# A change to a kernel

A Trainium2 kernel in raw Bass. Each change is traced through the code before it is run; then its result is given, and at the end why.

## The inputs

From the reference program:

~~~python
D_MODEL = 1024
BATCH = 1
SEQ = 256
DEPTH = 1
PLE_DIM = 256
N_DIFF_HEADS = 8
DIFF_HEAD_DIM = 64
DIFF_V_DIM = 2 * DIFF_HEAD_DIM
N_RET_HEADS = 4
RET_KEY_DIM = 128
RET_VAL_DIM = 2 * RET_KEY_DIM
D_FF = 4 * D_MODEL
Q_BLOCK = 128
RET_CHUNK = 128
EPS = 1e-6
DIFF_QK_W = N_DIFF_HEADS * 2 * DIFF_HEAD_DIM
DIFF_V_W = N_DIFF_HEADS * DIFF_V_DIM
RET_QK_W = N_RET_HEADS * RET_KEY_DIM
RET_V_W = N_RET_HEADS * RET_VAL_DIM
IN_SPLITS = (DIFF_QK_W, DIFF_QK_W, DIFF_V_W,
             RET_QK_W, RET_QK_W, RET_V_W, RET_V_W,
             D_MODEL, D_MODEL)
D_IN = sum(IN_SPLITS)
D_MIX = D_MODEL
MLA_HEADS = 8
MLA_NOPE = 64
MLA_ROPE = 32
MLA_V = 64
MLA_Q_RANK = 384
MLA_KV_RANK = 256
ROPE_BASE = 10000.0
MOBA_HEADS = 8
MOBA_HEAD_DIM = 64
MOBA_BLOCK = 256
MOBA_TOPK = 3
D_FF_2 = 2816
FFN_RES = 0.5
NEG_INF = -1e30
IN_SPLITS_2 = (MLA_Q_RANK, MLA_KV_RANK, MLA_ROPE,
             MOBA_HEADS * MOBA_HEAD_DIM, MOBA_HEADS * MOBA_HEAD_DIM, MOBA_HEADS * MOBA_HEAD_DIM)
def setup_inputs(seed=0):
    out = dict(first_inputs(seed))
    for name, value in second_inputs(seed + 1).items():
        if name != "x":
            out[name + "_2"] = value
    return out
def setup_inputs(seed=0):
    import zlib
    import numpy as np
    out = dict(_drawn_inputs(seed))
    spreads = {}
    factors = {'g_mix': 2.747,
     'lam_k1': 4.012,
     'lam_q2': 4.191,
     'g_diff_sub': 6.138,
     'g_ret_sub': 8.0,
     'g_mlp': 3.106,
     'g_ple': 200.0,
     'ffn1_norm_2': 6.52,
     'mix_norm_2': 6.453,
     'mla_q_norm_2': 8.0,
     'mla_kv_norm_2': 8.0,
     'ffn2_norm_2': 7.572,
     'final_norm_2': 20.45}
    for name, (base, spread) in spreads.items():
        noise = np.random.default_rng([zlib.crc32(name.encode()), seed]).standard_normal(out[name].shape)
        drawn = base * np.exp(spread * noise) if base else spread * noise
        out[name] = __import__('jax').numpy.asarray(drawn.astype(out[name].dtype))
    for name, factor in factors.items():
        out[name] = (out[name] * factor).astype(out[name].dtype)
    return out
~~~

## The kernel

This version passes the check below. Parts that the changes do not touch are left out, as marked.

~~~python
import math
from contextlib import ExitStack
import numpy as np
import concourse.bass as bass
from concourse import mybir
P = 128
D, TB, SEQ = 1024, 2, 256
KT = D // P
EPS = 1e-6
BIG = 1e30
RAW_SLOTS, HI_SLOTS = 6, 4
UNIT = 2048
HALF = 512
# ... lines 14 to 18 left out
DFF = 4096
LAM_INIT = 0.8 - 0.6 * math.exp(-0.3 * 0)
IN_CB = 16
FF2 = 2816
SUB = 256
LAST = ((0, HALF), (HALF, HALF + SUB), (HALF + SUB, D))
# ... lines 25 to 30 left out
U0, _n = {}, 0
for _name, _count in UNITS:
    U0[_name] = _n
# ... lines 34 to 54 left out
def work_batches():
    order = [("mix", 0, 0), ("mix", 1, 0), ("mix", 0, 1), ("mix", 1, 1)]
    for k in range(IN_CB):
        if k == 1:
            order += [("qk", 0, tb) for tb in range(TB)]
        if 6 <= k < 14:
            order += [("a", k - 6), ("v", k - 6)]
        if k == IN_CB - 1:
            order += [("ya", 0, 0)]
        if 12 <= k:
            order += [("rv", k - 12)]
    order += [("ya", 0, 1)]
    order += [("ya", 1, h) for h in range(2)]
    order += [("yr", tb, h) for tb in range(TB) for h in range(2)]
    order += [("m", tb, h) for tb in range(TB) for h in range(2)]
    order += [("mlp", tb, h) for tb in range(TB) for h in range(2)]
# ... lines 71 to 77 stand in the diff
        for j in range(BH // 2):
# ... lines 79 to 85 stand in the diff
    for k in range(6, IN_CB):
        if k - 5 < DH:
            order += [("d", k - 5, 0), ("d", k - 5, 1)]
        if 11 <= k < 15:
            order += [("r", k - 11)]
    order += [("b", h) for h in range(BH)] + [("l", h) for h in range(MH)]
    return {name: n for n, name in enumerate(order)}
# ... lines 93 to 95 left out
X_SUM = {"mlp": "out", "ple": "ff", "ffn1": "pg", "mix2": "f1", "ffn2": "o2"}
X_HALF = {name: TB * n for n, name in enumerate(X_SUM)}
COLUMN = {"mix": 0, "mlp": 32, "ple": 40, "ffn1": 48, "mid": 56, "mix2": 64, "ffn2": 72, "yr": 80}
BLOCKS = 4
SOFT = {("d", h, c): 2 * h + c for h in range(DH) for c in range(2)}
SOFT.update({("b", h): 2 * DH + h for h in range(BH)})
SOFT.update({("l", h): 2 * DH + BH + h for h in range(MH)})
SPLIT, LOW, _n, _m = {}, {}, 0, 0
for _name in WB:
    if _name[0] in COLUMN:
        SPLIT[_name], LOW[_name] = _n, _m
        _n, _m = _n + BLOCKS, _m + BLOCKS - 1
# ... lines 108 to 113 stand in the diff
def rows(cb):
    return 2 * sum(t < cb for t in TALL)
def alibi(h):
    return 2.0 ** (-8.0 * (h + 1) / 8)
def two_blocks(nc, x_d, p_d, g_mix, w_in, lam_q1, lam_k1, lam_q2, lam_k2, g_diff, g_ret, w_bd, w_br, w_out,
               g_mlp, w_ff1, w_ff2, g_ple, w_pg, w_pl, g_fin1, pos_d, g_ffn1, w_g1, w_u1, w_d1, g_mix2,
# ... lines 120 to 153 left out
    hB = [sb(f"hB_{s}", [P, KT, SEQ], f32r) for s in ("hi", "lo")]
# ... lines 155 to 166 left out
    def lay(start, *parts):
        out = []
        for name, shape, *dt in parts:
            out.append(sb(name, shape, dt[0] if dt else f32, start))
            start += -(-4 * int(np.prod(shape[1:])) // 32) * 32
        assert start <= nc.sbuf_usable_end, (name, start)
        return out
    qaT, kaT, va, qrT, krT, vr, gr, ga, yr, sT0, sT1 = lay(
        arena, ("qaT", [P, DH, SEQ]), ("kaT", [P, DH, SEQ]), ("va", [P, TB, D]), ("qrT", [P, RH, SEQ]),
        ("krT", [P, RH, SEQ]), ("vr", [P, TB, D]), ("gr", [P, TB, D]), ("ga", [P, TB, D]),
        ("yr", [P, TB, D]), ("sT0", [P, 384]), ("sT1", [P, 384]))
    (gg,) = lay(arena, ("gg", [P, TB, D]))
    qk_tm = lay(named["yr"], ("qk_tm0", [P, TB, HALF]), ("qk_tm1", [P, TB, HALF]))
    ones, diag, rs_row = lay(named["ga"] + 4 * HALF, ("ones", [P, P]), ("diag", [P, TB, P]), ("rs_row", [P, SEQ]))
    lam_v, lam_w = lay(named["ga"], ("lam_v", [P, 4, DHD]), ("lam_w", [P, 2, DHD]))
    L, aT0, aT1, bias0, bias1 = lay(named["hB_hi"], ("L", [P, 4, 384]), ("aT0", [P, 384]), ("aT1", [P, 384]),
                                    ("bias0", [P, 384]), ("bias1", [P, 384]))
    decay0, decay1 = lay(named["bias1"] + 4 * 384, ("decay0", [P, 384]), ("decay1", [P, 384]))
    aT, bias, decay, sT = [aT0, aT1], [bias0, bias1], [decay0, decay1], [sT0, sT1]
    fT0, fT1, act_r, act_f, pl_s, sg, pT0, pT1, p_sb, gain_mid, fE0, fE1 = lay(
        arena, ("fT_hi", [P, 4, SEQ], f32r), ("fT_lo", [P, 4, SEQ], f32r), ("act_r", [P, TB, HALF]),
        ("act_f", [P, TB, HALF]), ("pl_s", [P, TB, D]), ("sg", [P, TB, D]),
# ... lines 189 to 195 stand in the diff
        ("mkT", [P, 4, SEQ]), ("cq", [P, TB, QR]), ("ckv", [P, TB, KVR + ROPE]),
        ("q_tm", [P, TB, MH, MQ]), ("k_tm", [P, TB, MH, MQ]), ("v_tm", [P, TB, MH, MV]),
        ("qT", [MQ, MH, SEQ]), ("kT", [MQ, MH, SEQ]), ("pos_k", [P, SEQ]), ("posdist", [P, 384]),
        ("kr", [P, TB, ROPE]))
    (cT0,), (cT1,) = (lay(named[where], (name, [P, 5, SEQ], f32r)) for where, name in (("qT", "cT_hi"), ("kT", "cT_lo")))
    cT = [cT0, cT1]
    (yT,) = lay(named["src"], ("yT", [P, KT, SEQ]))
    (rope_t, rot_t) = lay(named["kr"] + 4 * TB * ROPE, ("rope_t", [P, TB, ROPE]), ("rot_t", [P, TB, MH, ROPE]))
    cos2, sin2, ang, turns_ = lay(named["rot_t"] + 4 * TB * MH * ROPE, ("cos2", [P, TB, ROPE]), ("sin2", [P, TB, ROPE]),
                                  ("ang", [P, TB, 16]), ("turns_", [P, TB, 16]))
    pos_ki, pos_qi, pos_q, freq = lay(named["turns_"] + 4 * TB * 16, ("pos_ki", [P, SEQ], i32), ("pos_qi", [P, TB], i32),
                                      ("pos_q", [P, TB]), ("freq", [P, 16]))
    (xg,) = lay(named["qT"], ("xg", [P, TB, D]))
    ctx = ExitStack()
    bank = [ctx.enter_context(nc.psum_tensor(f"bank{i}", [P, HALF], f32)) for i in range(8)]
    acc = lambda tb, c: bank[2 * tb + c]
    proj = lambda cb, tb: bank[2 * (cb % 2) + tb]
    up = lambda tb, i=1: bank[4 + tb if i else tb]
# ... lines 214 to 216 left out
    last_sum = lambda c0: bank[6] if c0 > HALF else acc(1, c0 // HALF)
    sems = {}
    def sem(name):
        sems[name] = ctx.enter_context(nc.semaphore(name))
        return sems[name]
# ... lines 222 to 227 left out
    lo_ready = sem("lo_ready")
    unit_used = sem("unit_used")
# ... lines 230 to 241 left out
    work_done = sem("work_done")
    work_out = [sem("work_out0"), sem("work_out1")]
    split_hi = sem("split_hi")
    proj_done, proj_out = sem("proj_done"), sem("proj_out")
    rows_out = sem("rows_out")
# ... lines 247 to 252 stand in the diff
    exp_ready = sem("exp_ready")
    comb_ready = sem("comb_ready")
    ysq, rsq = sem("ysq"), sem("rsq")
    ystd, rstd_r, cstd = sem("ystd"), sem("rstd_r"), sem("cstd")
    gates_ready = sem("gates_ready")
# ... lines 258 to 275 left out
    def _(sp):
        def load(u, pieces, turns=0):
            if u >= RAW_SLOTS:
                sp.wait_ge(unit_used, u - RAW_SLOTS + 1 + 12 * turns)
            for dst, w in pieces:
                sp.dma_start(dst, w).then_inc(raw_in[u % RAW_SLOTS], 16)
        def narrow(u, w, kt0, n, c0, cols, turns=0):
            view = unit_view(raw[u % RAW_SLOTS], n, cols)
            h = -(-n // 2)
            load(u, [(view[:, a:b, :], w[(kt0 + a) * P:(kt0 + b) * P, bass.ds(c0, cols)]
                      .rearrange("(t p) n -> p t n", p=P)) for a, b in ((0, h), (h, n))], turns)
        def wide(u, w, row0, turns=0):
            view = unit_view(raw[u % RAW_SLOTS], 2, D)
            load(u, [(view[:, j, :], w[bass.ds(row0 + j * P, P), :]) for j in range(2)], turns)
        def gate_up(u, w_g, w_u, kt0, c0, turns=0):
            view = unit_view(raw[u % RAW_SLOTS], 4, 2 * SUB)
            load(u, [(view[:, :, s * SUB:(s + 1) * SUB], w[kt0 * P:(kt0 + 4) * P, bass.ds(c0, SUB)]
                      .rearrange("(t p) n -> p t n", p=P)) for s, w in enumerate((w_g, w_u))], turns)
# ... lines 294 to 310 left out
        load_piece(5)
        for cb in range(IN_CB):
            for j in range(0 if cb else 2, 2):
                narrow(U0["in"] + 2 * cb + j, w_in, 4 * j, 4, cb * HALF, HALF)
        for name, w in (("bd", w_bd), ("br", w_br), ("out", w_out)):
# ... lines 316 to 351 stand in the diff
                narrow(U0["in2"] + 2 * n + j, w_in2, 4 * j, 4, c0, cols)
        for j in range(2):
            narrow(U0["uq"] + j, w_uq, 0, 3, j * QR, QR)
        wide(U0["ukv"], w_ukv, 0)
        for n, j in enumerate(O2_ROWS):
            wide(U0["o2"] + n, w_out2, 2 * j * P)
        gated(U0["f2"], w_g2, w_u2, w_d2)
# ... lines 359 to 363 left out
    def rows_of(name):
        kind, b = name[0], work(name)
        if kind == "p":
            return [t[:, :, :] for t in pT], b[:, :].rearrange("p (k t) -> p k t", t=SEQ)
        if kind == "ckv":
            return [t[:, 3:5, :] for t in cT], b[:, :].rearrange("p (k t) -> p k t", t=SEQ)
        if kind in ("ff", "f1", "f2"):
            tb, k0, n, pair = name[2], 0 if kind == "ff" else 2 * (name[1] % 2), 4 if kind == "ff" else 2, fT
        elif kind == "cq":
            tb, k0, n, pair = name[1], 0, 3, cT
        else:
            tb, k0, n, pair = name[1], 4 * name[2], 4, hB if kind in ("ya", "m", "ple") else hA
# ... lines 376 to 384 left out
    def _(pe):
# ... lines 386 to 391 left out
        def products(outs, h, kt0, n, tb, u, cols, first, last, du=0, t0=0, operand=None):
            if u > 1:
                pe.wait_ge(lo_ready, u + 1 + du)
            for t in range(t0, n):
# ... lines 396 to 399 left out
                elif u < 2:
                    pe.wait_ge(lo_ready, u + 1)
# ... lines 402 to 409 left out
        def turn(name, blocks, dw=0):
# ... lines 411 to 417 left out
        def turned(name, dw=0):
            n = WB[name]
            pe.wait_ge(work_out[n % 2], n // 2 + 1 + dw)
# ... lines 421 to 425 left out
        def turn_rows(name, buf, tb, halves=range(2)):
# ... lines 427 to 436 left out
        def narrow_block(out, name, u, tb, cols, middle=None):
            for j in range(2):
                mm = products([out], hA, 4 * j, 4, tb, u + j, cols, j == 0, j == 1, operand=name)
                if tb:
                    mm.then_inc(unit_used, 1)
                if middle and j == 0:
                    middle()
            return mm
        def scores(name, q, k, h):
# ... lines 446 to 449 left out
            pe.matmul(b[:, P:384], q[:, h, P:SEQ], k[:, h, :], start=True, stop=True).then_inc(score_done, 1)
# ... lines 451 to 487 left out
        def tall(cb, u):
            for j in range(2):
                pe.wait_ge(lo_ready, u + j + 1)
# ... lines 491 to 500 left out
                mm.then_inc(unit_used, 1)
# ... lines 502 to 507 left out
        def first_products(t0, t1):
            out = proj(0, 0)[:, :]
            for t in range(t0, t1):
# ... lines 511 to 522 left out
                else:
                    pe.wait_ge(lo_ready, 1)
# ... lines 525 to 533 left out
        for cb in range(IN_CB):
# ... lines 535 to 541 left out
            elif cb == 0:
# ... lines 543 to 555 left out
                products(sums[1], hA, 0, 4, 1, 0, HALF, False, False, t0=2, operand="mix").then_inc(unit_used, 1)
                products(sums[0], hA, 4, 4, 0, 1, HALF, False, True, operand="mix").then_inc(proj_done, 1)
                products(sums[1], hA, 4, 4, 1, 1, HALF, False, True, operand="mix").then_inc(unit_used, 1)
            else:
                for j in range(2):
# ... lines 561 to 566 left out
                    mm.then_inc(unit_used, 1)
# ... lines 568 to 599 left out
        def square_product(name, h, u0, operand, before=None, steps=()):
            steps = dict(steps)
            for tb in range(TB):
                acc_free(name, tb)
                for j in range(4):
# ... lines 605 to 609 left out
                    if tb:
                        mm.then_inc(unit_used, 1)
                    elif j == 3:
                        mm.then_inc(acc_done, 1)
                    if (tb, j) in steps:
                        steps[tb, j]()
# ... lines 616 to 619 left out
        square_product("bd", hB, U0["bd"], "ya",
                       steps={(0, 0): lambda: turn_rows("ya", src, 0, (1,)), (0, 1): lambda: src_turn("ya", 1),
                              (1, 1): lambda: yr_turn(0)})
        square_product("br", hA, U0["br"], "yr", steps={(0, 1): lambda: yr_turn(1), (1, 2): lambda: src_turn("m", 0)})
        square_product("out", hB, U0["out"], "m",
                       steps={(0, 2): lambda: src_turn("m", 1), (1, 2): lambda: src_turn("mlp", 0)})
        def ff_up0(u0, norm):
            out = [up(0, 0)[:, :]]
            products(out, hA, 0, 4, 0, u0, HALF, True, False, operand=norm)
            turn_rows(norm, x, 1, (0,))
            products(out, hA, 4, 2, 0, u0 + 1, HALF, False, False, operand=norm)
            turn_rows(norm, x, 1, (1,))
            products(out, hA, 4, 4, 0, u0 + 1, HALF, False, True, t0=2, operand=norm).then_inc(up_done, 1)
            narrow_block(up(1, 0)[:, :], norm, u0, 1, HALF)
        def ff_turn(name, i, done, cols, di=0, blocks=range(TB)):
# ... lines 635 to 657 stand in the diff
                        pe.wait_ge(up_out, 2 * (i - 1) + tb + 1)
                    mm = products([up(tb)[:, :]], hA, 4 * j, 4, tb, u + j, HALF, j == 0, j == 1)
                    if j and tb == 0:
                        mm.then_inc(up_done, 1)
                mm.then_inc(unit_used, 1)
        def relu_down(i, tb, j):
            pe.wait_ge(f_ready, i + 1)
            if i == j == 0:
                acc_free("ff", tb)
# ... lines 667 to 680 stand in the diff
                pe.wait_ge(pl_out, 1)
            turned(("p",))
            mm = products([bank[4 + c][:, :] for c in range(2)], pT, 0, 2, tb, U0["pl"], D, True, True)
            mm.then_inc(unit_used if tb else pl_done, 1)
        ple_product(0)
        for tb in range(TB):
            for j in range(2):
                mm = relu_down(last, tb, j)
                if tb:
                    mm.then_inc(unit_used, 1)
            if tb == 0:
                mm.then_inc(acc_done, 1)
        src_turn("ple", 0)
        ple_product(1)
        square_product("pg", hB, U0["pg"], "ple",
                       before=lambda tb: tb and pe.wait_ge(pl_out, 2),
                       steps={(0, 1): lambda: src_turn("ple", 1), (1, 1): lambda: src_turn("ffn1", 0)})
        def gated(name, norm, base):
# ... lines 699 to 744 stand in the diff
            if kind == "b":
                half = slice(h % 2 * BD, h % 2 * BD + BD)
                scores(("b", h), mqT[half], mkT[half], h // 2)
            else:
                scores(("l", h), qT, kT, h)
        def pair(kind, j, beside, between=None):
# ... lines 751 to 763 left out
            for h in (2 * j, 2 * j + 1):
                turned((kind + "a", h))
# ... lines 766 to 782 left out
        for n, (_, cols) in enumerate(IN2):
# ... lines 784 to 786 left out
            if n == 0:
                pe.wait_ge(acc_out, 2 * ACC["f1"] + 1)
                narrow_block(proj(cb, 0)[:, :], "mix2", u, 0, cols, lambda: src_turn("mix2", 1))\
                    .then_inc(proj_done, 1)
                pe.wait_ge(acc_out, 2 * ACC["f1"] + 2)
                narrow_block(proj(cb, 1)[:, :], "mix2", u, 1, cols)
            else:
                for j in range(2):
                    for tb in range(TB):
# ... lines 796 to 798 left out
                        if tb:
                            mm.then_inc(unit_used, 1)
                        if (n, j, tb) in between:
                            between[n, j, tb]()
        def queries(n):
            cb = CB_UQ + n
            pe.wait_ge(proj_out, copies(cb - 1))
            for tb in range(TB):
                turned(("cq", tb))
                mm = products([proj(cb, tb)[:, 0:QR]], cT, 0, 3, tb, U0["uq"] + n, QR, True, True)
                mm.then_inc(unit_used if tb else proj_done, 1)
        def keys_values(tb):
# ... lines 811 to 814 left out
            mm.then_inc(unit_used if tb else proj_done, 1)
# ... lines 816 to 833 left out
        def output(n, tb, t0=0, t1=2):
# ... lines 835 to 839 left out
        def output_step(n, tb):
            mm = output(n, tb)
            if tb:
                mm.then_inc(unit_used, 1)
        for tb in range(TB):
# ... lines 845 to 864 left out
        output(2, 1, t0=1).then_inc(unit_used, 1)
        output(3, 0).then_inc(acc_done, 1)
        output(3, 1, t1=1)
        src_turn("ffn2", 0)
        output(3, 1, t0=1).then_inc(unit_used, 1)
        gated("f2", "ffn2", DFF // HALF + FF2 // SUB)
    @block.scalar
    def _(act):
        def loads(u):
            return 32 * (u // RAW_SLOTS + (u % RAW_SLOTS > 1))
        def hi(u, turns=0):
            if u >= N_UNITS:
                return
            if u >= HI_SLOTS:
                act.wait_ge(unit_used, u - HI_SLOTS + 1 + 12 * turns)
            act.wait_ge(raw_in[u % RAW_SLOTS], loads(u) + 64 * turns)
            w = unit_width(u)
            act.activation(w_hi[u % HI_SLOTS][:, 0:w], raw[u % RAW_SLOTS][:, 0:w], ACT.Copy).then_inc(hi_ready, 1)
        def split(name, di=0):
            act.wait_ge(work_done, WB[name] + 1 + 2 * di)
            (dst, _), b = rows_of(name)
            if name[0] not in COLUMN:
                act.activation(dst, b, ACT.Copy).then_inc(split_hi, 1)
                return
            c0 = COLUMN[name[0]] + BLOCKS * name[2]
            act.wait_ge(g_ready, 1 if name[0] == "mix" else 2)
            for n in range(BLOCKS):
                act.activation(dst[:, n, :], b[:, n, :], ACT.Copy, scale=g_col[:, c0 + n:c0 + n + 1]).then_inc(split_hi, 1)
# ... lines 893 to 911 left out
        def proj_ready(cb, tb, last_unit):
            if tb == 0:
                act.wait_ge(proj_done, cb + 1)
            else:
                act.wait_ge(unit_used, last_unit + 1)
        def proj_copy(cb):
            dst = [(qk_tm[cb % 2], 0)] * 4 + [(va, 0), (va, HALF)] + [(qk_tm[cb % 2], 0)] * 2
            dst += [(b, c) for b in (vr, gr, ga, gg) for c in (0, HALF)]
            buf, c0 = dst[cb]
# ... lines 921 to 931 left out
        def weights_copy(name, h):
            n = WB[name, h]
            act.wait_ge(work_done, n + 1)
            act.activation(aT[h % 2][:, :], work((name, h))[:, 0:384], ACT.Copy).then_inc(work_out[n % 2], 1)
# ... lines 936 to 942 left out
        def ret_y(h):
            n = WB["rv", h]
            act.wait_ge(work_done, n + 1)
            act.activation(yr[:, :, h * RV:(h + 1) * RV], work(("rv", h))[:, :].rearrange("p (t n) -> p t n", n=RV),
                           ACT.Copy).then_inc(work_out[n % 2], 1)
# ... lines 948 to 953 left out
        def first_piece(n):
            act.wait_ge(first_in[n], 16)
            u, cols = (0, slice(n * HALF, (n + 1) * HALF)) if n < 4 else (1, slice((n - 4) * 2 * HALF, (n - 3) * 2 * HALF))
            act.activation(w_hi[u][:, cols], raw[u][:, cols], ACT.Copy).then_inc(hi_ready if n in (3, 5) else first_hi, 1)
        def first_split(n):
# ... lines 959 to 963 left out
            for k in (n, n + 1):
                act.activation(hA[0][:, k, 0:P], first_bank(k), ACT.Copy, scale=g_col[:, k:k + 1]).then_inc(split_hi, 1)
# ... lines 966 to 979 left out
        for k in range(IN_CB + 1):
# ... lines 981 to 991 left out
            if k == 2:
                act.wait_ge(row_done, 1)
                act.activation(rs_row[:, :], bank[5][:, 0:SEQ], ACT.Copy).then_inc(row_ready, 1)
# ... lines 995 to 1022 left out
        hi(U0["ff"])
        squares("mlp", 0)
        hi(U0["ff"] + 1)
        split_rows("mlp", 0)
        hi(U0["ff"] + 2)
        squares("mlp", 1)
        split_rows("mlp", 1)
        hi(U0["ff"] + 3)
        def step_ready(i, tb, last_unit, di=0, du=0):
            if tb == 0:
# ... lines 1033 to 1040 stand in the diff
            act.activation((fT, fE)[i % 2][0][:, :, :], relu_T[:, :, :], ACT.Copy).then_inc(f_hi, 1)
        relu(0, 0)
# ... lines 1043 to 1059 stand in the diff
            else:
                act.wait_ge(unit_used, U0["pl"] + 1)
            for c in range(2):
                s = act.activation(pl_s[:, tb, c * HALF:(c + 1) * HALF], bank[4 + c][:, :], ACT.Copy)
            s.then_inc(pl_out, 1)
        def ple_gate(tb):
            if tb == 0:
                act.wait_ge(acc_done, ACC["pg"] + 1)
            else:
                act.wait_ge(unit_used, U0["pg"] + 4)
# ... lines 1070 to 1084 left out
        hi(U0["f1"])
        squares("mid", 0)
        split_rows("ffn1", 0)
        hi(U0["f1"] + 1)
        ple_gate(1)
        squares("ffn1", 0)
        split_rows("ffn1", 1)
        hi(U0["f1"] + 2)
        squares("mid", 1)
        hi(U0["f1"] + 3)
        squares("ffn1", 1)
# ... lines 1096 to 1130 stand in the diff
            for tb in range(TB):
                proj_ready(CB_IN2 + n, tb, U0["in2"] + 2 * n + 1)
                act.activation(buf[:, tb, :], proj(CB_IN2 + n, tb)[:, 0:cols], ACT.Copy, scale=inv_rms("mix2", tb))\
                   .then_inc(proj_out, 1)
        def cat_split(n):
            b = WB[("l" if n < 2 else "b") + "v", 2 * (n % 2) + 1]
            for k in (b - 3, b):
                act.wait_ge(work_out[k % 2], k // 2 + 1)
            act.activation(hA[0][:, 2 * n:2 * n + 2, :], yT[:, 2 * n:2 * n + 2, :], ACT.Copy).then_inc(cat_hi, 1)
        def pair(kind, j, last):
            weights_copy(kind + "a", 2 * j)
            if not last:
# ... lines 1143 to 1186 left out
        def heads_copy(first, buf):
            for j in (1, 3):
                act.wait_ge(heads_done, first + j + 1)
                act.activation(buf[:, 2 * j:2 * j + 2, :], bank[j][0:MQ, :].rearrange("p (h t) -> p h t", t=SEQ),
                               ACT.Copy).then_inc(heads_out[1], 1)
# ... lines 1192 to 1201 left out
        for tb in range(TB):
# ... lines 1203 to 1230 left out
        def last_square(n):
            c0, c1 = LAST[n]
            act.wait_ge(half_added, n + 1)
            act.wait_ge(square_sum, SQ["final", 0] + 1)
            act.activation(junk[:, c0:c1], x[:, 1, c0:c1], ACT.Square, accum_out=ss2[:, n:n + 1]).then_inc(half_squared, 1)
        last_square(0)
        act.wait_ge(x_gain, 2)
        act.activation(src[:, 0, :], xg[:, 0, :], ACT.Copy, scale=inv_rms("final", 0)).then_inc(scaled, 1)
# ... lines 1239 to 1242 left out
        act.activation(src[:, 1, CUT:D], xg[:, 1, CUT:D], ACT.Copy, scale=inv_rms("final", 1)).then_inc(scaled, 1)
        act.wait_ge(scaled, 2)
        act.dma_start(out_d[P:2 * P, CUT:D], src[:, 1, CUT:D]).then_inc(out_done, 16)
    @block.vector
    def _(vec):
# ... lines 1248 to 1252 left out
        def lo(u, du=0):
            if u >= N_UNITS:
                return
            vec.wait_ge(hi_ready, u + 1 + du)
            w = unit_width(u)
            vec.tensor_tensor(w_lo[u % RAW_SLOTS][:, 0:w], raw[u % RAW_SLOTS][:, 0:w],
                              w_hi[u % HI_SLOTS][:, 0:w].bitcast(f32), ALU.subtract).then_inc(lo_ready, 1)
        def lo_half(u, n):
# ... lines 1261 to 1264 left out
            if n:
                t.then_inc(lo_ready, 1)
        def split(name, di=0):
            if name[0] in COLUMN:
                low_blocks(name, range(BLOCKS))
                return
            (hi, dst), b = rows_of(name)
            vec.wait_ge(split_hi, SPLIT[name] + 1 + 2 * di)
            vec.tensor_tensor(dst, b, hi.bitcast(f32), ALU.subtract).then_inc(work_out[WB[name] % 2], 1)
        def low_blocks(name, blocks):
            (hi, dst), b = rows_of(name)
            c0 = COLUMN[name[0]] + BLOCKS * name[2]
# ... lines 1277 to 1284 left out
        def sums_ready(name, tb):
            if tb == 0:
                vec.wait_ge(acc_done, ACC[name] + 1)
            else:
                vec.wait_ge(unit_used, U0[name] + dict(UNITS)[name])
# ... lines 1290 to 1328 left out
        def first_piece(n):
# ... lines 1330 to 1334 left out
            vec.tensor_tensor(w_lo[u][:, cols], raw[u][:, cols], w_hi[u][:, cols].bitcast(f32), ALU.subtract)\
               .then_inc(lo_ready if n in (3, 5) else first_lo, 1)
# ... lines 1337 to 1361 left out
        for k in range(IN_CB):
# ... lines 1363 to 1378 left out
            if step in TALL:
                dst, b0 = {1: (qaT, 4), 2: (kaT, 0), 3: (kaT, 4), 6: (qrT, 0), 7: (krT, 0)}[step]
                vec.wait_ge(row_ready, 1)
                for b in range(2):
                    if b:
                        vec.wait_ge(unit_used, U0["in"] + 2 * step + 2)
                    else:
                        vec.wait_ge(proj_done, step + 1)
                    vec.tensor_tensor(dst[:, b0 + 2 * b:b0 + 2 * b + 2, :],
                                      proj(step, b)[:, :].rearrange("p (h t) -> p h t", t=SEQ),
                                      rs_row[:, :].unsqueeze(1).to_broadcast([P, 2, SEQ]), ALU.mult).then_inc(rows_out, 1)
# ... lines 1390 to 1434 left out
        for tb in range(TB):
# ... lines 1436 to 1476 left out
        lo(U0["ff"] + 2)
        lo(U0["ff"] + 3)
        def square(i, tb, r=0):
            vec.wait_ge(act_ready, 2 * i + tb + 1 + 6 * r)
            vec.scalar_tensor_tensor(out=act_f[:, tb, :], in0=up(tb, i)[:, :], scalar=0.0, in1=act_r[:, tb, :],
                                     op0=ALU.max, op1=ALU.mult).then_inc(up_out, 1)
        square(0, 0)
        lo(U0["ff"] + 4)
        square(0, 1)
        split(("p",))
        def relu_turn(i):
            vec.wait_ge(up_out, 2 * i + 2)
            whole = act_f[:, :, :].rearrange("p t (k j f) -> p t k j f", j=4, f=32)
            there = relu_T[:, :, :].rearrange("p k (t a c) -> p t k a c", a=4, c=32)
            for a in range(4):
                for j in range(4):
                    t = vec.transpose(there[32 * j:32 * j + 32, :, :, a, :], whole[32 * a:32 * a + 32, :, :, j, :])
            t.then_inc(relu_turned, 1)
        def relu_low(i):
# ... lines 1496 to 1515 stand in the diff
        lo(U0["pg"] + 1)
        split_rows("ple", 0)
        x_add("ff", 1, rs2[:, 1:2])
        lo(U0["pg"] + 2)
        lo(U0["pg"] + 3)
# ... lines 1521 to 1536 left out
        lo(U0["f1"])
        split_rows("ffn1", 0)
        mid_norm(0)
        lo(U0["f1"] + 1)
        mid(1)
        split_rows("ffn1", 1)
        lo(U0["f1"] + 2)
        mid_norm(1)
        lo(U0["f1"] + 3)
        def gated(name, norm_in, base, norm_out):
            u, n = U0[name], FF2 // SUB
            def multiply(i, tb, r=0):
                n = SQ[norm_in, tb]
# ... lines 1550 to 1589 stand in the diff
                return vec.scalar_tensor_tensor(out=xs, in0=acc(tb, c)[:, :], scalar=0.5, in1=xs, op0=ALU.mult, op1=ALU.add)
            def by_gain(tb, c):
                cols = slice(c * HALF, (c + 1) * HALF)
                vec.tensor_tensor(xg[:, tb, cols], x[:, tb, cols], gain[:, cols], ALU.mult).then_inc(x_gain, 1)
            sums_ready("f2", 0)
# ... lines 1595 to 1597 left out
            vec.wait_ge(acc_out, 2 * ACC["f2"] + 1)
            for c in range(2):
                by_gain(0, c)
            for n, (c0, c1) in enumerate(LAST):
                vec.wait_ge(last_half, n + 1)
                xs, end = x[:, 1, c0:c1], D if n == 1 else c1
                vec.scalar_tensor_tensor(out=x[:, 1, c0:end], in0=last_sum(c0)[:, 0:end - c0], scalar=0.5,
                                         in1=x[:, 1, c0:end], op0=ALU.mult, op1=ALU.add).then_inc(half_added, 1)
                if n:
# ... lines 1607 to 1609 left out
                    part = vec.tensor_scalar(ss2[:, 4:5], ss2[:, 0:1], 1.0 / D, EPS, ALU.mult, ALU.add) if n == 1 else \
                        vec.scalar_tensor_tensor(out=ss2[:, 5:6], in0=ss2[:, 1:2], scalar=1.0 / D, in1=ss2[:, 4:5],
# ... lines 1612 to 1614 left out
                vec.tensor_tensor(xg[:, 1, c0:c1], xs, gain[:, c0:c1], ALU.mult).then_inc(x_gain, 1)
# ... lines 1616 to 1676 left out
        def cat_split(n):
            vec.wait_ge(cat_hi, O2_ROWS.index(n) + 1)
            vec.tensor_tensor(hA[1][:, 2 * n:2 * n + 2, :], yT[:, 2 * n:2 * n + 2, :],
                              hA[0][:, 2 * n:2 * n + 2, :].bitcast(f32), ALU.subtract).then_inc(cat_ready, 1)
# ... lines 1681 to 1704 left out
        for tb in range(TB):
# ... lines 1706 to 1713 left out
        for tb in range(TB):
# ... lines 1715 to 1720 left out
        for tb in range(TB):
# ... lines 1722 to 1728 left out
        for tb in range(TB):
            if tb == 0:
                vec.wait_ge(proj_done, CB_UQ + 2)
            else:
                vec.wait_ge(unit_used, U0["uq"] + 2)
# ... lines 1734 to 1784 left out
    def _(pool):
# ... lines 1786 to 1790 left out
        def load_gain(name, *parts):
            c0 = 0
            for g in parts:
                n = g.shape[-1]
                pool.dma_start(gain[:, c0:c0 + n], g.partition_broadcast(P)).then_inc(gain_in, 16)
# ... lines 1796 to 1799 left out
        def rstd(name):
            for tb in range(TB):
                n = SQ[name, tb]
                pool.wait_ge(square_sum, n + 1)
                inverse_rms(ss[:, n:n + 1], ms[:, n:n + 1], rs[:, n:n + 1], D).then_inc(rstd_ready, 1)
        def head_bias(k, base, slope, scale):
            pool.tensor_scalar(bias[k % 2][:, :], base, slope / scale, 1.0, ALU.mult, ALU.mult).then_inc(bias_ready, 1)
# ... lines 1807 to 1811 left out
        pool.wait_ge(unit_used, 1)
# ... lines 1813 to 1843 left out
        for tb in range(TB):
# ... lines 1845 to 1848 left out
        for tb in range(TB):
            m, n = SQ["mid", tb], SQ["ffn1", tb]
            pool.wait_ge(square_sum, m + 1)
            inverse_rms(ss[:, m:m + 1], ms[:, m:m + 1], rs[:, m:m + 1], D).then_inc(rstd_ready, 1)
# ... lines 1853 to 1866 left out
        for n, cols in enumerate((QR, KVR)):
# ... lines 1868 to 1885 left out
        inverse_rms(ss[:, n:n + 1], ms[:, n:n + 1], rs[:, n:n + 1], D).then_inc(rstd_ready, 1)
# ... lines 1887 to 1927 left out
~~~

## The check

Each version is built for the chip and then run in the instruction-level simulator with its race detector on. The run must end, and the outputs must be finite and agree with the reference within bounds. A version can fail by a data race, a semaphore race, a deadlock, NaN or inf, wrong values, a read of memory that it has not written, or a refusal by the build. The simulator fills memory that was never written with NaN and refuses most reads of bytes that still belong to an earlier tile. The race detector takes semaphore waits and drains, with what follows from them, as order. Queue order serves between TensorE's matmuls and transposes, except in the row-tile case below; on another engine it does not order a compute instruction's write after an earlier compute instruction's read, whatever the distance. It also counts as data races, when nothing orders them, two engines on one PSUM bank and 32-partition quadrant, reads included; two matmuls from different row tiles of one tiling mode into one bank and quadrant; and two Pool instructions in which different Q7 cores both read or both write the same 16 partitions, the cores being counted from each operand's start partition. A wait on an engine's compute instruction covers its earlier compute instructions. Most reads of SBUF or PSUM bytes last written under another tensor's name are refused, padding included.

## Change 1, to the kernel above

~~~diff
--- before.py
+++ after.py
@@ -71,7 +71,6 @@
     order += [("p",)]
     order += [("ple", tb, h) for tb in range(TB) for h in range(2)]
     order += [("ffn1", tb, h) for tb in range(TB) for h in range(2)]
-    order += [("f1", i, tb) for i in range(FF2 // SUB) for tb in range(TB)]
     order += [("mix2", tb, h) for tb in range(TB) for h in range(2)]
     order += [("mq", tb) for tb in range(TB)] + [("cq", 0), ("cq", 1), ("ckv",)] + [("mk", tb) for tb in range(TB)]
     for kind in "bl":
@@ -79,7 +78,6 @@
             order += [(kind + "a", 2 * j), (kind + "a", 2 * j + 1)]
             order += [(kind + "v", j)]
     order += [("ffn2", tb, h) for tb in range(TB) for h in range(2)]
-    order += [("f2", i, tb) for i in range(FF2 // SUB) for tb in range(TB)]
     return {name: n for n, name in enumerate(order)}
 def score_maps():
     order = [("d", 0, 0), ("d", 0, 1)]
@@ -108,6 +106,7 @@
     elif _name[0] in ("p", "ya", "m", "ff", "f1", "f2", "cq", "ckv"):
         SPLIT[_name] = _n
         _n += 1
+TURNED = {"f1": 0, "f2": FF2 // SUB}
 TALL = (1, 2, 3, 6, 7)
 def copies(cb):
     return 2 * (cb - sum(t < cb for t in TALL))
@@ -189,7 +188,7 @@
         ("pT_hi", [P, 2, SEQ], f32r), ("pT_lo", [P, 2, SEQ], f32r), ("p_sb", [P, TB, 256]), ("gain_mid", [P, D]),
         ("fE_hi", [P, 4, SEQ], f32r), ("fE_lo", [P, 4, SEQ], f32r))
     fT, pT, fE = [fT0, fT1], [pT0, pT1], [fE0, fE1]
-    (relu_T,) = lay(named["fE_lo"] + 16 * SEQ, ("relu_T", [P, 4, SEQ]))
+    act_T, relu_T = lay(named["fE_lo"] + 16 * SEQ, ("act_T", [P, 2, SEQ]), ("relu_T", [P, 4, SEQ]))
     (mix_t,) = lay(named["va"], ("mix_t", [P, TB, D]))
     (mq_tm, mk_tm, mv, mqT, mkT, cq, ckv, q_tm, k_tm, v_tm, qT, kT, pos_k, posdist, kr) = lay(
         arena, ("mq_tm", [P, TB, 512]), ("mk_tm", [P, TB, 512]), ("mv", [P, TB, 512]), ("mqT", [P, 4, SEQ]),
@@ -247,6 +246,7 @@
     ones_ready, diag_ready, row_done, row_ready = (sem(n) for n in ("ones_ready", "diag_ready", "row_done", "row_ready"))
     acc_done, acc_out = sem("acc_done"), sem("acc_out")
     relu_turned, f_hi, f_ready = sem("relu_turned"), sem("f_hi"), sem("f_ready")
+    act_turned, turned_hi, turned_lo = sem("act_turned"), sem("turned_hi"), sem("turned_lo")
     up_done, act_ready, up_out = sem("up_done"), sem("act_ready"), sem("up_out")
     score_done, score_out = sem("score_done"), sem("score_out")
     bias_ready = sem("bias_ready")
@@ -316,36 +316,37 @@
             for j in range(4):
                 wide(U0[name] + j, w, 2 * j * P)
         u = U0["ff"]
-        for j in range(2):
-            narrow(u + j, w_ff1, 4 * j, 4, 0, HALF)
+        for i in range(2):
+            for j in range(2):
+                narrow(u + 2 * i + j, w_ff1, 4 * j, 4, i * HALF, HALF)
         def ff_step(u, i, turns=0):
             for j in range(2):
                 narrow(u + j, w_ff1, 4 * j, 4, i * HALF, HALF, turns)
             for j in range(2):
-                wide(u + 2 + j, w_ff2, i * HALF - HALF + 2 * j * P, turns)
-        ff_step(u + 2, 1)
+                wide(u + 2 + j, w_ff2, i * HALF - 2 * HALF + 2 * j * P, turns)
         with sp.Fori(0, 2) as r:
             for j in range(3):
-                ff_step(u + 6 + 4 * j, 3 * r + 2 + j, r)
-        for j in range(2):
-            wide(u + 30 + j, w_ff2, DFF - HALF + 2 * j * P)
+                ff_step(u + 4 + 4 * j, 3 * r + 2 + j, r)
+        for j in range(4):
+            wide(u + 28 + j, w_ff2, DFF - 2 * HALF + 2 * j * P)
         wide(U0["pl"], w_pl, 0)
         for j in range(4):
             wide(U0["pg"] + j, w_pg, 2 * j * P)
         def gated(u, w_g, w_u, w_d):
-            for j in range(2):
-                gate_up(u + j, w_g, w_u, 4 * j, 0)
+            for i in range(2):
+                for j in range(2):
+                    gate_up(u + 2 * i + j, w_g, w_u, 4 * j, i * SUB)
             def step(i, r=0, turns=0):
-                v = u + 2 + 3 * (i - 1)
+                v = u + 4 + 3 * (i - 2)
                 for j in range(2):
                     gate_up(v + j, w_g, w_u, 4 * j, r * (4 * SUB) + i * SUB, turns)
-                wide(v + 2, w_d, r * (4 * SUB) + (i - 1) * SUB, turns)
-            step(1)
+                wide(v + 2, w_d, r * (4 * SUB) + (i - 2) * SUB, turns)
+            step(2)
             with sp.Fori(0, 2) as r:
-                for i in range(2, 6):
+                for i in range(3, 7):
                     step(i, r, r)
-            step(FF2 // SUB - 1)
-            wide(u + 32, w_d, FF2 - SUB)
+            for n in range(2):
+                wide(u + 31 + n, w_d, FF2 - 2 * SUB + n * SUB)
         gated(U0["f1"], w_g1, w_u1, w_d1)
         for n, (c0, cols) in enumerate(IN2):
             for j in range(2):
@@ -635,23 +636,21 @@
             for tb in blocks:
                 pe.wait_ge(up_out, done - 1 + tb + 2 * di)
                 turn((name, i, tb), [act_f[:, tb, j * P:(j + 1) * P] for j in range(cols // P)], di)
-        def ff_up(u, name, i, steps, cols, du=0, di=0):
+        def ff_up(u, steps, du=0, di=0):
             for j in range(2):
                 for tb in range(TB):
-                    if j == 0 and i > 1:
+                    if j == 0:
                         pe.wait_ge(up_out, 2 * steps - 1 + tb + 2 * di)
                     mm = products([up(tb)[:, :]], hA, 4 * j, 4, tb, u + j, HALF, j == 0, j == 1, du)
                     if j and tb == 0:
                         mm.then_inc(up_done, 1)
                 mm.then_inc(unit_used, 1)
-                if j == 0:
-                    ff_turn(name, i - 1, 2 * steps, cols, di)
         u = U0["ff"]
         ff_up0(u, "mlp")
         pe.wait_ge(p_in, 16)
         turn(("p",), [p_sb[:, tb, k * P:(k + 1) * P] for k in range(2) for tb in range(TB)])
         def relu_up(i):
-            u = U0["ff"] + 2 + 4 * (i - 1)
+            u = U0["ff"] + (2 if i == 1 else 4 * (i - 1))
             for j in range(2):
                 for tb in range(TB):
                     if j == 0 and i > 1:
@@ -667,14 +666,15 @@
                 pe.wait_ge(up_out, 2)
             last = i == DFF // HALF - 1
             return products([acc(tb, c)[:, :] for c in range(2)], (fT, fE)[i % 2], 2 * j, 2, tb,
-                            U0["ff"] + (30 if last else 4 + 4 * i) + j, D, i == j == 0, last and j == 1)
+                            U0["ff"] + (6 + 4 * i if i < DFF // HALF - 2 else 28 + 2 * last) + j, D, i == j == 0, last and j == 1)
         last = DFF // HALF - 1
         for i in range(1, last + 1):
             relu_up(i)
-            for j in range(2):
-                for tb in range(TB):
-                    mm = relu_down(i - 1, tb, j)
-                mm.then_inc(unit_used, 1)
+            for d in {1: (), last: (last - 2, last - 1)}.get(i, (i - 2,)):
+                for j in range(2):
+                    for tb in range(TB):
+                        mm = relu_down(d, tb, j)
+                    mm.then_inc(unit_used, 1)
         pe.wait_ge(up_out, 2 * (last + 1))
         def ple_product(tb):
             if tb:
@@ -699,46 +699,41 @@
             u, n = U0[name], FF2 // SUB
             ff_up0(u, norm)
             def down(v, i, tb, r=0, first=False, last=False):
-                turned((name, i, tb), 4 * r)
+                pe.wait_ge(turned_lo, TURNED[name] + i + 1 + 4 * r)
                 return products([acc(tb, c)[:, :] for c in range(2)], fT, 2 * (i % 2), 2, tb, v, D, first, last,
                                 12 * r)
             def step(i, r=0):
-                v = u + 2 + 3 * (i - 1)
-                ff_up(v, name, i, base + i, SUB, 12 * r, 4 * r)
+                v = u + 4 + 3 * (i - 2)
+                ff_up(v, base + i, 12 * r, 4 * r)
                 for tb in range(TB):
-                    if i == 1:
+                    if i == 2:
                         acc_free(name, tb)
                         pe.wait_ge(up_out, 2 * base + 2)
-                    mm = down(v + 2, i - 1, tb, r, i == 1)
+                    mm = down(v + 2, i - 2, tb, r, i == 2)
                 mm.then_inc(unit_used, 1)
-            step(1)
+            ff_up(u + 2, base + 1)
+            step(2)
             with pe.Fori(0, 2) as r:
-                for i in range(2, 6):
+                for i in range(3, 7):
                     step(i, r)
-            v, i = u + 2 + 3 * (n - 2), n - 1
-            pe.wait_ge(up_out, 2 * (base + i))
-            narrow_block(up(0)[:, :], None, v, 0, HALF, lambda: ff_turn(name, i - 1, 2 * (base + i), SUB))\
-                .then_inc(up_done, 1)
-            narrow_block(up(1)[:, :], None, v, 1, HALF, lambda: ff_turn(name, i, 2 * (base + n), SUB, blocks=(0,)))
-            down(v + 2, i - 1, 0)
-            ff_turn(name, i, 2 * (base + n), SUB, blocks=(1,))
-            down(v + 3, i, 0, last=True).then_inc(acc_done, 1)
+            v, i = u + 31, n - 1
+            down(v, i - 1, 0)
+            down(v + 1, i, 0, last=True).then_inc(acc_done, 1)
             if name == "f1":
-                down(v + 2, i - 1, 1).then_inc(unit_used, 1)
+                down(v, i - 1, 1).then_inc(unit_used, 1)
                 src_turn("mix2", 0)
-                down(v + 3, i, 1, last=True).then_inc(unit_used, 1)
+                down(v + 1, i, 1, last=True).then_inc(unit_used, 1)
             else:
-                turned((name, i - 1, 1))
-                turned((name, i, 1))
-                pe.wait_ge(lo_ready, v + 4)
+                pe.wait_ge(turned_lo, TURNED[name] + n)
+                pe.wait_ge(lo_ready, v + 2)
                 for c0, c1 in LAST:
                     out = last_sum(c0)[:, 0:c1 - c0]
-                    for w, k0 in ((v + 2, 2 * ((i - 1) % 2)), (v + 3, 2 * (i % 2))):
+                    for w, k0 in ((v, 2 * ((i - 1) % 2)), (v + 1, 2 * (i % 2))):
                         for t in range(2):
                             todo = product([out], fT, k0 + t, 1, w, t * D + c0)
                             for m, (o, a, b) in enumerate(todo):
-                                mm = pe.matmul(o, a, b, start=c0 > HALF and (w, t, m) == (v + 2, 0, 0),
-                                               stop=(w, t, m) == (v + 3, 1, 2))
+                                mm = pe.matmul(o, a, b, start=c0 > HALF and (w, t, m) == (v, 0, 0),
+                                               stop=(w, t, m) == (v + 1, 1, 2))
                     mm.then_inc(last_half, 1)
         gated("f1", "ffn1", DFF // HALF)
         def head_scores(kind, h):
@@ -1033,8 +1028,8 @@
                 act.wait_ge(up_done, i + 1 + di)
             else:
                 act.wait_ge(unit_used, last_unit + 1 + du)
-        def relu(i, tb, r=0):
-            step_ready(i, tb, U0["ff"] + 1 + (4 * i - 2 if i else 0), 3 * r, 12 * r)
+        def relu(i, tb):
+            step_ready(i, tb, U0["ff"] + ((1, 3)[i] if i < 2 else 4 * i - 3))
             act.activation(act_r[:, tb, :], up(tb, i)[:, :], ACT.Relu).then_inc(act_ready, 1)
         def relu_split(i):
             act.wait_ge(relu_turned, i + 1)
@@ -1043,17 +1038,23 @@
         hi(U0["ff"] + 4)
         relu(0, 1)
         split(("p",))
-        for i in range(1, DFF // HALF):
-            v = U0["ff"] + 2 + 4 * (i - 1)
+        hi(U0["ff"] + 5)
+        relu_split(0)
+        hi(U0["ff"] + 6)
+        for tb in range(TB):
+            relu(1, tb)
+        for i in range(2, DFF // HALF):
+            v = U0["ff"] + 4 * (i - 1)
             hi(v + 3)
-            if i == 1:
-                relu_split(0)
+            relu_split(i - 1)
             hi(v + 4)
             for tb in range(TB):
                 relu(i, tb)
             hi(v + 5)
-            relu_split(i)
             hi(v + 6)
+        hi(U0["ff"] + 31)
+        relu_split(DFF // HALF - 1)
+        hi(U0["ff"] + 32)
         def ple_copy(tb):
             if tb == 0:
                 act.wait_ge(pl_done, 1)
@@ -1096,35 +1097,37 @@
         def gated(name, norm, base):
             u, n = U0[name], FF2 // SUB
             def silu(i, tb, r=0):
-                step_ready(base + i, tb, u + 1 + (3 * i - 1 if i else 0), 4 * r, 12 * r)
+                step_ready(base + i, tb, u + (1, 3)[i] if i < 2 else u + 3 * i - 1, 4 * r, 12 * r)
                 act.activation(act_r[:, tb, 0:SUB], up(tb, i)[:, 0:SUB], ACT.Silu, scale=inv_rms(norm, tb))\
                    .then_inc(act_ready, 1)
+            def turned_split(i, r=0):
+                act.wait_ge(act_turned, TURNED[name] + i + 1 + 4 * r)
+                act.activation(fT[0][:, 2 * (i % 2):2 * (i % 2) + 2, :], act_T[:, :, :], ACT.Copy).then_inc(turned_hi, 1)
             silu(0, 0)
             silu(0, 1)
             hi(u + 4)
+            hi(u + 5)
+            turned_split(0)
+            hi(u + 6)
+            silu(1, 0)
+            silu(1, 1)
             def step(i, r=0):
-                v = u + 2 + 3 * (i - 1)
+                v = u + 4 + 3 * (i - 2)
+                if i > 2:
+                    hi(v + 2, r)
                 hi(v + 3, r)
-                for tb in range(TB):
-                    split((name, i - 1, tb), 4 * r)
+                turned_split(i - 1, r)
                 hi(v + 4, r)
                 for tb in range(TB):
                     silu(i, tb, r)
-                hi(v + 5, r)
-            step(1)
+            step(2)
             with act.Fori(0, 2) as r:
-                for i in range(2, 6):
+                for i in range(3, 7):
                     step(i, r)
-            v, i = u + 2 + 3 * (n - 2), n - 1
-            for tb in range(TB):
-                split((name, i - 1, tb))
-            hi(v + 3)
-            silu(i, 0)
-            split((name, i, 0))
-            hi(v + 4)
-            silu(i, 1)
-            split((name, i, 1))
-            hi(v + 5)
+            hi(u + 33)
+            act.wait_ge(unit_used, u + 31)
+            turned_split(n - 1)
+            hi(u + 34)
         gated("f1", "ffn1", DFF // HALF)
         def in2_copy(n):
             buf, cols = [(cq, QR), (ckv, KVR + ROPE), (mq_tm, 512), (mk_tm, 512), (mv, 512)][n]
@@ -1496,20 +1499,26 @@
             vec.wait_ge(f_hi, i + 1)
             hi, dst = (t[:, :, :] for t in (fT, fE)[i % 2])
             vec.tensor_tensor(dst, relu_T[:, :, :], hi.bitcast(f32), ALU.subtract).then_inc(f_ready, 1)
-        for i in range(1, DFF // HALF):
-            v = U0["ff"] + 2 + 4 * (i - 1)
-            if i == 1:
-                relu_turn(0)
+        relu_turn(0)
+        lo(U0["ff"] + 5)
+        relu_low(0)
+        lo(U0["ff"] + 6)
+        for tb in range(TB):
+            square(1, tb)
+        relu_turn(1)
+        for i in range(2, DFF // HALF):
+            v = U0["ff"] + 4 * (i - 1)
             lo(v + 3)
-            if i == 1:
-                relu_low(0)
+            relu_low(i - 1)
             lo(v + 4)
             for tb in range(TB):
                 square(i, tb)
             relu_turn(i)
             lo(v + 5)
-            relu_low(i)
             lo(v + 6)
+        lo(U0["ff"] + 31)
+        relu_low(DFF // HALF - 1)
+        lo(U0["ff"] + 32)
         lo(U0["pg"])
         vec.wait_ge(rs2_ready, 1)
         x_add("ff", 0, rs2[:, 0:1])
@@ -1550,40 +1559,53 @@
                 vec.wait_ge(act_ready, 2 * (base + i) + tb + 1 + 8 * r)
                 vec.scalar_tensor_tensor(out=act_f[:, tb, 0:SUB], in0=up(tb, i)[:, SUB:2 * SUB], scalar=rs[:, n:n + 1],
                                          in1=act_r[:, tb, 0:SUB], op0=ALU.mult, op1=ALU.mult).then_inc(up_out, 1)
+            def turn_act(i, r=0):
+                vec.wait_ge(up_out, 2 * (base + i) + 2 + 8 * r)
+                whole = act_f[:, :, 0:SUB].rearrange("p t (k j f) -> p t k j f", j=4, f=32)
+                there = act_T[:, :, :].rearrange("p k (t a c) -> p t k a c", a=4, c=32)
+                for a in range(4):
+                    for j in range(4):
+                        t = vec.transpose(there[32 * j:32 * j + 32, :, :, a, :], whole[32 * a:32 * a + 32, :, :, j, :])
+                t.then_inc(act_turned, 1)
+            def turned_low(i, r=0):
+                vec.wait_ge(turned_hi, TURNED[name] + i + 1 + 4 * r)
+                hi, dst = (t[:, 2 * (i % 2):2 * (i % 2) + 2, :] for t in fT)
+                vec.tensor_tensor(dst, act_T[:, :, :], hi.bitcast(f32), ALU.subtract).then_inc(turned_lo, 1)
             multiply(0, 0)
             multiply(0, 1)
             lo(u + 4)
+            turn_act(0)
+            lo(u + 5)
+            turned_low(0)
+            lo(u + 6)
+            multiply(1, 0)
+            multiply(1, 1)
             def step(i, r=0):
-                v = u + 2 + 3 * (i - 1)
+                v = u + 4 + 3 * (i - 2)
+                turn_act(i - 1, r)
+                if i > 2:
+                    lo(v + 2, 12 * r)
                 lo(v + 3, 12 * r)
-                for tb in range(TB):
-                    split((name, i - 1, tb), 4 * r)
+                turned_low(i - 1, r)
                 lo(v + 4, 12 * r)
                 for tb in range(TB):
                     multiply(i, tb, r)
-                lo(v + 5, 12 * r)
-            step(1)
+            step(2)
             with vec.Fori(0, 2) as r:
-                for i in range(2, 6):
+                for i in range(3, 7):
                     step(i, r)
-            v, i = u + 2 + 3 * (n - 2), n - 1
-            for tb in range(TB):
-                split((name, i - 1, tb))
-            lo(v + 3)
-            multiply(i, 0)
-            split((name, i, 0))
-            lo(v + 4)
-            multiply(i, 1)
-            split((name, i, 1))
-            lo(v + 5)
+            turn_act(n - 1)
+            turned_low(n - 1)
+            lo(u + 33)
             if norm_out == "final":
                 final_norm()
             else:
                 x_add(name, 0, 0.5)
+                lo(u + 34)
                 split_rows(norm_out, 0)
                 x_add(name, 1, 0.5)
                 split_rows(norm_out, 1)
-                lo(v + 6)
+                lo(u + 35)
         def final_norm():
             def add(tb, c):
                 xs = x[:, tb, c * HALF:(c + 1) * HALF]
~~~

### Trace

1. The hunks in order.
- `work_batches`: the 22 `f1` and 22 `f2` entries leave `WB`, so `SPLIT` and work-bank counts shift.
- `TURNED = {"f1": 0, "f2": 11}` is new.
- `act_T` [P,2,SEQ] is placed after `fE_lo`, and `relu_T` moves up 2048 bytes.
- Three semaphores: `act_turned`, `turned_hi`, `turned_lo`.
- SP: weight units are reordered so that two up steps come first and down lags by two.
- PE: `ff_up`, `relu_up`, `relu_down` and `gated` use the new unit numbers. PE transposes of `act_f` go, and `down` waits on `turned_lo`.
- Scalar and Vector, ff: new order of `hi`/`lo`, `relu_split`, `relu_low`.
- Scalar and Vector, gated: `turned_split`, `turn_act`, `turned_low` replace the `split` calls.

2. Work banks. Do 22 removed entries disturb `work_out[n % 2]`? 22 is even, so parity is kept and each bank loses 11 entries on both the waiting and the incrementing side. `SPLIT` and `LOW` are built by iterating `WB`. All removed turns lose their `turned` and `split` calls too; `ff_turn` stays as an uncalled definition. This closes.

3. Space and overlap, as offsets from `arena`. `fT` 8192, `act_r`/`act_f` 8192, `pl_s`/`sg` 16384, `pT` 4096, `p_sb` 2048, `gain_mid` 4096 and `fE` 8192 make 51200. `act_T` is 51200–53248 and `relu_T` 53248–57344. The first layout already reaches 68608, so the space fits.
Is anything alive there? In the second layout `qT` is 42240–50432, `kT` 50432–58624 and `pos_k` starts at 58624, above `relu_T`'s end. `xg` lies on `qT` and ends at 50432, below `act_T`, so `final_norm` does not touch it. `cT_lo`, on `kT`, is written after f1: its input comes from in2 products, which PE issues after `down(10)` waited on `turned_lo`. `ga` is 49152–57344; its mixing use precedes the `out` product. No overlap in time.

4. ff units. SP: 0,1 up0; 2,3 up1; `ff_step(u + 4 + 4 * j, 3 * r + 2 + j, r)` gives up i at 4(i-1), +1 and down i-2 at +2, +3, for i=2..7, ending at 27; then 28..31 for the last 1024 rows.
PE: `relu_up(2)` uses 4 and `relu_up(7)` 24. `relu_down(0)` uses 6, `relu_down(5)` 26, `relu_down(6)` 28, `relu_down(7)` 30. For i=7 the tuple is (5, 6), so `unit_used` follows unit order. The loop is 12 units per turn, a multiple of 6 and 4, matching `64 * turns`.
Scalar: `hi` runs 5, 6, then 7..10, up to 27..30, 31, 32 without gap; Vector's `lo` matches. Last unit for `relu(i)` is 3 at i=1 and 4i-3 after. These agree.

5. ff buffers. `relu_split(i-1)` writes pair (i-1)%2, last read by `relu_down(i-3)` in units 4i-6 and 4i-5. Before it, `hi(v + 3)` is unit 4i-1 and waits `unit_used` for 4i-4 units, exactly enough. For `relu_split(7)`, `hi(31)` waits for units through 27, which is `relu_down(5)`. `relu_low` inherits this through `f_hi`.
Can `relu_turn(i)` overwrite `relu_T` while `relu_low(i-1)` reads it? Vector queue order does not count, but `vec.wait_ge(up_out, 2 * i + 2)` waits on Vector's own `square(i,1)`, issued after `relu_low(i-1)`, and a wait covers earlier instructions. `square(i)` over `act_f` follows `relu(i)`, which Scalar issues after `relu_split(i-1)` waited on `relu_turned`. Closed.

6. ff progress. At i=2, `hi(8)` needs unit 4, so PE's up2 needs `square(1)` and lo 4, 5; all were issued earlier. `hi(10)` needs unit 6, `relu_down(0)`, whose `f_ready` and lo 6 exist. At i=7, `hi(30)` needs unit 26, `relu_down(5)`; `hi(32)` needs unit 28, `relu_down(6)`, and `relu_low(6)` precedes. No cycle.

7. Gated units. 0,1 up0; 2,3 up1; v=u+4+3(i-2) for i=2..10, with down i-2 at v+2; last v=u+28, then u+31 and u+32. In `Fori`, i=3..6 covers u+7..u+18 and the next turn u+19..u+30. Columns at r=1 are 7..10 times SUB, rows 5..8. The tail takes rows FF2-512 and FF2-256.
Scalar `hi`: 4, 5, 6, 7, 8, then 9..20, 21..32, 33, 34. Vector `lo`: the same, with 34 moved behind `x_add(name, 0, 0.5)` and 35 last. `silu`'s last unit u+3i-1 equals v+1.

8. Gated counts. `multiply(i,tb)` makes `up_out` 2(base+i)+tb+1; `ff_up` waits 2·steps-1+tb, that of step i-1. With r it adds 8, and `down` adds 4 to `turned_lo`. `TURNED` separates 11 events of f1 from those of f2. `down`'s slot `2 * (i % 2)` is stable, since four steps per turn keep parity.

9. New data path. `turn_act`: both views are [32,2,2,32] with t, k order; `there` sends row 32a+c of token block t to column 128t+32a+c, and feature 128k+32j+f to partition 32j+f of block k. That is the layout `down` reads, two k blocks by SEQ. All 16 block pairs are written, so `act_T` is full before `turned_split`. The operands are SBUF fp32, in starting quadrants 0–3. The same form serves `relu_T`, whose output already needs separate t and k strides; only the input stride 512 with k count 2 is new. The Trainium skill gives VectorE transpose as 32×32 blocks to SBUF.

10. Gated hazards. `act_T`: `turn_act(i)` waits on `multiply(i,1)`, issued after `turned_low(i-1)`, which itself waited for `turned_hi`. Both readers are covered, across the `Fori` back edge too. `act_f` and `act_r`: Scalar's `turned_split(i-1)` waits on `act_turned` before `silu(i)`, and `multiply(i)` waits on `act_ready`.
`fT`: `turned_split(i-1)` overwrites what `down(i-3)` read, unit v-1; `hi(v + 3, r)` waits for v units, just enough. At the end `hi(u+33)` waits only for u+30 units, and in f2 it returns at once. Is `down(8)`, unit u+30, still reading slot 0? `act.wait_ge(unit_used, u + 31)` closes that.

11. Gated progress. In step i, `hi(v+3)` needs `down(i-3)`, whose `turned_low` and `lo` are one step older. `hi(v+4)` needs unit v; its `lo` was issued in step i-1 and `multiply(i-1)` too. At the end, unit u+30 needs `turned_low(8)`, issued in step 9. `ff_up(u + 2, base + 1)` now waits for `multiply(0,·)`, which needs only up0. No cycle.

12. PSUM. `down(…, 0, first)` starts banks 0–3 after `up_out` 2·base+2, when banks 0 and 1 are read. `last_sum` uses bank 6, formerly guarded by `turned` on f2. Its last work use is now an `ffn2` turn, which is an operand of the up products; the operand wait itself is in lines left out, but those products cannot be right without it. `lo_ready` v+2 covers unit u+32.

13. Weighed: no fault found. The riskiest access is the final `turned_split(10)` into `fT` slot 0, closed by `act.wait_ge(unit_used, u + 31)`. Next is reuse of `act_T`, closed by `up_out`. What remains is unseen code that might depend on `WB` numbers. The forecast is a pass.

Verdict before the run: it passes the check (chance of passing: 87 in 100).

### Result

The version passed the check. It also gave the right result on a Trainium2 chip.

## Why change 1 passed

A near version read memory that it had not written, or went out of bounds:

~~~text
RuntimeError: Attempt to read data for sbuf tensor raw0_70 (id: 27) accessed memory that's potentially conflicting with
  - w_lo0_76 (line 131, 
~~~

From that version to this one:

~~~diff
--- before.py
+++ after.py
@@ -1114,4 +1114,6 @@
             def step(i, r=0):
                 v = u + 4 + 3 * (i - 2)
+                if i > 2:
+                    hi(v + 2, r)
                 hi(v + 3, r)
                 turned_split(i - 1, r)
@@ -1119,9 +1121,9 @@
                 for tb in range(TB):
                     silu(i, tb, r)
-                hi(v + 5, r)
             step(2)
             with act.Fori(0, 2) as r:
                 for i in range(3, 7):
                     step(i, r)
+            hi(u + 33)
             act.wait_ge(unit_used, u + 31)
             turned_split(n - 1)
~~~

The fragile place is the unit loaded just after a `gated` section. Inside `Fori`, `hi` computes its slot and `unit_width(u)` from a static index; only the semaphore counts move with `r`. The static index must therefore stand for a unit of the same width 12 units later.

In the near version Scalar ended each step with `hi(v + 5, r)`. At i=6, v is u+16, so the call names u+21, which at r=1 stands for u+33. For f1 that is past its 33 units: the first in2 unit, `narrow` with four k blocks of QR=384, 1536 columns instead of 2048. The last 512 columns of `raw0` were not reloaded and still held bytes written as `w_lo0`. The message names exactly that pair. With the visible section sizes, u+33 is likely unit 114, slot 0; the `UNITS` lines and `unit_width` are left out, and that `w_lo` shares bytes with `raw` is read from the message.

Here, with `if i > 2: hi(v + 2, r)` in place of `hi(v + 5, r)`, the loop ends with `hi(v + 4, r)` at u+20, or u+32 on the second turn, a full-width unit. `hi(u + 33)` follows outside, with its own width. Vector's `lo` already had this shape. In f2 the near form would likely also wait for a unit never loaded (not run). The rule, that bytes last written under another name are refused, comes from the check and the message.

The trace in hindsight. The forecast was right. Step 7 came nearest to deciding it: its `hi` sequence, 9..20 and 21..32 in the loop and 33 after it, is correct. It checked only which units are met, not the width that a static index gives on the second turn, so the riskiest point stayed unnamed.

On recount, one detail is off: step 11 calls the `turned_low` of `down(i-3)` one step older, but `turned_low(i-3)` is issued in step i-2, two steps older; this only adds slack. Sizes (51200, 53248, 57344, 68608), unit numbers and the waits of steps 5, 10 and 11 all hold.

Step 12 rested on left-out lines for the operand wait before bank 6 is used. Step 3 did not follow `act_T` over `kT` in f2. The simulator pass, race detector on, settles both for the check, along with the concern about unseen uses of `WB` numbers.

To carry over. When a software pipeline is shifted inside a hardware loop whose helpers take widths from a static unit index, check the last call of the last turn: the real unit must still lie in the same section and have the width of the unit named.
